# A change to a kernel

A Trainium2 kernel in Tile. Each change is traced through the code before it is run; then its result is given, and at the end why.

## The inputs

From the reference program:

~~~python
D_MODEL = 1024
BATCH = 1
SEQ = 1024
DEPTH = 2
N_EVEN = (DEPTH + 1) // 2
N_ODD = DEPTH // 2
MIX_WIDTH = D_MODEL
A_WIDTH = MIX_WIDTH // 2
A_GROUPS = 4
A_GROUP_DIM = A_WIDTH // A_GROUPS
CHUNK = 128
B_WIDTH = MIX_WIDTH - A_WIDTH
POOL_WINDOWS = (2, 4, 8, 16)
B_GROUPS = len(POOL_WINDOWS)
B_GROUP_DIM = B_WIDTH // B_GROUPS
C_HEADS = 4
C_QK_DIM = 64
C_V_DIM = 2 * C_QK_DIM
C_WIDTH = C_HEADS * C_V_DIM
C_QK_WIDTH = C_HEADS * 2 * C_QK_DIM
Q_BLOCK = 128
D_WIDTH = MIX_WIDTH - C_WIDTH
CONV_WIDTH = 3
REL_BUCKETS = 32
REL_MAX_DIST = 128
D_FF = 4 * D_MODEL
EPS = 1e-6
EVEN_IN = 2 * A_WIDTH + B_WIDTH
ODD_IN = 2 * C_QK_WIDTH + C_WIDTH + 3 * D_WIDTH
kernel_name = "hybrid_gmlp_pool_diffattn_shortconv"
_drawn_inputs = setup_inputs
def setup_inputs(seed: int = 0) -> dict:
    key = jax.random.key(seed)
    ks = jax.random.split(key, 20)
    nrm = lambda k, shape, scale: jax.random.normal(k, shape, jnp.float32) * scale
    gain = lambda k, shape: 1.0 + 0.05 * jax.random.normal(k, shape, jnp.float32)
    return {
        "x": nrm(ks[0], (BATCH, SEQ, D_MODEL), 1.0),
        "rel_bias_table": nrm(ks[1], (REL_BUCKETS, C_HEADS), 0.5),
        "norm_g": gain(ks[2], (DEPTH, 4, D_MODEL)),
        "even_w_in": nrm(ks[3], (N_EVEN, D_MODEL, EVEN_IN), D_MODEL ** -0.5),
        "even_ln_g": gain(ks[4], (N_EVEN, A_WIDTH)),
        "even_ln_b": nrm(ks[5], (N_EVEN, A_WIDTH), 0.02),
        "even_spatial_w": nrm(ks[6], (N_EVEN, A_GROUPS, CHUNK, CHUNK), CHUNK ** -0.5),
        "even_spatial_b": gain(ks[7], (N_EVEN, A_GROUPS, CHUNK)),
        "even_pool_w": nrm(ks[8], (N_EVEN, B_GROUPS, B_GROUP_DIM, B_GROUP_DIM), B_GROUP_DIM ** -0.5),
        "even_pool_scale": gain(ks[9], (N_EVEN, B_WIDTH)),
        "even_w_out": nrm(ks[10], (N_EVEN, MIX_WIDTH, D_MODEL), MIX_WIDTH ** -0.5),
        "odd_w_in": nrm(ks[11], (N_ODD, D_MODEL, ODD_IN), D_MODEL ** -0.5),
        "odd_lambda": nrm(ks[12], (N_ODD, 4, C_QK_DIM), 0.1),
        "odd_subln_g": gain(ks[13], (N_ODD, C_V_DIM)),
        "odd_conv_w": nrm(ks[14], (N_ODD, CONV_WIDTH, D_WIDTH), CONV_WIDTH ** -0.5),
        "odd_w_out": nrm(ks[15], (N_ODD, MIX_WIDTH, D_MODEL), MIX_WIDTH ** -0.5),
        "ffn_w1": nrm(ks[16], (DEPTH, D_MODEL, D_FF), D_MODEL ** -0.5),
        "ffn_w2": nrm(ks[17], (DEPTH, D_FF, D_MODEL), D_FF ** -0.5),
    }
def setup_inputs(seed=0):
    import zlib
    import numpy as np
    out = dict(_drawn_inputs(seed))
    spreads = {}
    factors = {'even_ln_g': 3.444, 'even_ln_b': 7.781, 'odd_lambda': 3.384, 'odd_subln_g': 3.964}
    for name, (base, spread) in spreads.items():
        noise = np.random.default_rng([zlib.crc32(name.encode()), seed]).standard_normal(out[name].shape)
        drawn = base * np.exp(spread * noise) if base else spread * noise
        out[name] = __import__('jax').numpy.asarray(drawn.astype(out[name].dtype))
    for name, factor in factors.items():
        out[name] = (out[name] * factor).astype(out[name].dtype)
    return out
~~~

## The kernel

This version passes the check below. Parts that the changes do not touch are left out, as marked.

~~~python
import heapq
import math
from contextlib import ExitStack
import numpy as np
import concourse.bass as bass
import concourse.tile as tile
from concourse import mybir
from concourse.masks import make_identity
from concourse._compat import with_exitstack
F32 = mybir.dt.float32
F32R = mybir.dt.float32r
BF16 = mybir.dt.bfloat16
AF = mybir.ActivationFunctionType
ALU = mybir.AluOpType
AX = mybir.AxisListType
P = 128
S = 1024
DM = 1024
EPS = 1e-6
NSLOT = 50
NEG = -1e30
WINDOWS = (2, 4, 8, 16)
LAMBDA_INIT = 0.8 - 0.6 * math.exp(-0.3 * 1)
SCALE = 64 ** -0.5
class Slots:
    def __init__(self, pool, n):
        self.pool = pool
        self.free = list(range(n))
        self.cool = [0.0] * n
        self.k = None
        self.n = 0
        self.low = n
        self.live = {}
    def get(self, shape, dtype, name):
        if not self.free:
            raise RuntimeError(f"out of SBUF slots at {name}: {sorted(self.live.values())}")
        i = min(self.free, key=lambda j: self.cool[j])
        self.free.remove(i)
        self.low = min(self.low, len(self.free))
        self.n += 1
        self.live[i] = name
        t = self.pool.tile(shape, dtype, tag=f"s{i}", name=f"{name}_{self.n}")
        return Slot(self, i, t)
class Slot:
    def __init__(self, owner, i, t):
        self.owner, self.i, self.t = owner, i, t
    def put(self, after=0.0):
        o = self.owner
        o.free.append(self.i)
        o.cool[self.i] = o.k.clock + after
        del o.live[self.i]
        self.t = None
class Bank:
    def __init__(self, k, i, t):
        self.k, self.i, self.t = k, i, t
    def put(self):
        self.k.banks.append(self.i)
        self.t = None
class Unit:
    def __init__(self, src, ready=None):
        self.src, self.ready = src, ready
        self.raw = self.hi = self.lo = None
        self.state = 0
        self.t_load = 0.0
class Weights:
    def __init__(self, k):
        self.k = k
        self.units = []
        self.nl = self.ns = 0
        self.live = 0
        self.cap = 4
        self.ahead = 2
        self.rate = 1
        self.reserve = 0
    def add(self, src, ready=None):
        u = Unit(src, ready)
        self.units.append(u)
        return u
    def load(self, pieces=1):
        u = self.units[self.nl]
        u.raw = self.k.slots.get([P, 1024], F32, "raw")
        for j in range(pieces):
            f = slice(j * 1024 // pieces, (j + 1) * 1024 // pieces)
            self.k.nc.sync.dma_start(u.raw.t[:, f], u.src[:, f])
        u.t_load = self.k.clock
        u.state = 1
        self.nl += 1
# ... lines 88 to 101 left out
    def pump(self):
        for _ in range(self.rate):
            self.pump1()
    def pump1(self):
        if (self.ns < self.nl and self.live < self.cap and self.k.clock - self.units[self.ns].t_load >= 4.0
                and len(self.k.slots.free) >= 2 + self.reserve):
            self.split()
        while (self.nl < len(self.units) and self.nl - self.ns < self.ahead and len(self.k.slots.free) >= 1 + self.reserve
               and self.live + self.nl - self.ns <= self.cap
               and (self.units[self.nl].ready is None or self.units[self.nl].ready())):
            self.load()
    def use(self, u):
        while u.state < 2:
            if self.ns == self.nl:
                nxt = self.units[self.nl]
                assert nxt.ready is None or nxt.ready()
                self.load()
            self.split()
        return u
    def done(self, u):
        u.hi.put()
        u.lo.put()
        self.live -= 1
class Trunk:
    def __init__(self, ctx, tc, a):
# ... lines 127 to 130 left out
        self.small = ctx.enter_context(tc.tile_pool(name="small", bufs=1))
        self.tiny = ctx.enter_context(tc.tile_pool(name="tiny", bufs=5))
        self.slots = Slots(ctx.enter_context(tc.tile_pool(name="slots", bufs=1)), NSLOT)
        self.slots.k = self
        self.psp = ctx.enter_context(tc.tile_pool(name="psp", bufs=1, space=bass.MemoryType.PSUM))
        self.banks = list(range(8))
        dram = ctx.enter_context(tc.tile_pool(name="dram", bufs=1, space=bass.MemoryType.DRAM))
        self.hd = [dram.tile([S, DM], F32, name=f"hd{i}") for i in range(3)]
        self.ydd = dram.tile([2, 2, P, S], F32, name="ydd")
        self.skew = dram.tile([4, P * 384], F32, name="skew")
        self.W = Weights(self)
        self.ydone = {}
        self.xn = [[[None] * 4 for _ in range(2)] for _ in range(2)]
        self.xready = [[False, False], [False, False]]
        self.pend = {}
        self.xr = {}
        self.hs = [dram.tile([7, 4, P, 2048], F32, name=f"hs{i}") for i in range(2)]
    def later(self, dt, fn):
        self.seq += 1
        heapq.heappush(self.q, (self.clock + dt, self.seq, fn))
    def step(self):
        while self.q and self.q[0][0] <= self.clock:
            heapq.heappop(self.q)[2]()
        self.W.pump()
    def pe(self, us):
        self.clock += us
    def wait(self, cond):
        while not cond():
            t, _, fn = heapq.heappop(self.q)
            self.clock = max(self.clock, t)
            fn()
    def ps(self, name="ps"):
        b = self.banks.pop(0)
        self.banks.append(b)
        return self.psp.tile([P, 512], F32, tag=f"ps{b}", name=name)
    def hold(self, name):
        b = self.banks.pop(0)
        return Bank(self, b, self.psp.tile([P, 512], F32, tag=f"ps{b}", name=name))
    def tn(self, n, name):
        return self.tiny.tile([P, n], F32, tag=name, name=name)
    def bcast(self, ap, n, offset=0):
        return bass.AP(tensor=ap.tensor, offset=ap.offset + offset, ap=[[0, P], [1, n]])
    def gain(self, layer, j):
        s = self.slots.get([P, DM], F32, "gain")
        self.nc.gpsimd.dma_start(s.t, self.bcast(self.a["norm_g"], DM, (layer * 4 + j) * DM))
        return s
    def setup(self):
        nc, a = self.nc, self.a
        self.ident = self.small.tile([P, P], F32, name="ident")
        self.junk = self.small.tile([P, DM], BF16, name="junk")
        self.gcol = self.small.tile([P, 64], F32, name="gcol")
        nc.scalar.dma_start(self.gcol, a["gcol"])
        nc.vector.memset(self.junk[:, :512], 0.0)
        nc.scalar.copy(self.junk[:, 1000:1001], self.junk[:, :1])
        ps = self.ps("warm")
        for _ in range(12):
            nc.tensor.matmul(ps, self.junk[:, :P], self.junk[:, :512], start=True, stop=True)
        make_identity(nc, self.ident)
        self.mhalf = self.small.tile([P, 1], F32, name="mhalf")
        nc.vector.memset(self.mhalf, -0.5)
        self.r0 = self.small.tile([P, 8], F32, name="r0")
    def rstd(self, ms, name):
        r = self.tn(1, name)
        self.nc.gpsimd.tensor_tensor(r, ms, self.mhalf, op=ALU.pow)
        return r
    def mm3(self, ps, ah, al, bh, bl, start, stop, more=False):
        mm = self.nc.tensor.matmul
        mm(ps, ah, bh, start=start, stop=False, skip_group_check=more)
        mm(ps, ah, bl, start=False, stop=False, skip_group_check=more)
        mm(ps, al, bh, start=False, stop=stop, skip_group_check=more)
    def split_to(self, hi, lo, ps, scale=None):
        nc = self.nc
        if scale is None:
            nc.scalar.copy(hi, ps)
            nc.vector.tensor_tensor(lo, ps, hi.bitcast(F32), op=ALU.subtract)
        else:
            nc.scalar.activation(hi, ps, AF.Copy, scale=scale)
            nc.vector.scalar_tensor_tensor(lo, ps, scale, hi.bitcast(F32), op0=ALU.mult, op1=ALU.subtract)
    def square(self, acc, ap, scale=1.0 / 32):
        self.nc.scalar.activation(self.junk[:, :ap.shape[-1]], ap, AF.Square, scale=scale, accum_out=acc)
    def pre_norm(self, i, h, norm, ht):
        nc = self.nc
        ms = self.tn(1, "prem")
        self.square(ms, ht)
        nc.vector.tensor_scalar(ms, ms, EPS, None, op0=ALU.add)
        r = self.rstd(ms, "prer")
        def fin():
            x = self.slots.get([P, DM], F32, "x")
            nc.scalar.activation(x.t, ht, AF.Copy, scale=r[:, 0:1])
            h.put()
            self.pend[i] = x
            if all(j in self.pend for j in (i, i ^ 1)):
                self.later(3.0, lambda: self.pair(i // 4, (i % 4) // 2, norm))
        self.later(2.0, fin)
    def pair(self, tg, j, norm):
        nc = self.nc
        ts = [self.pend.pop(tg * 4 + 2 * j + t) for t in range(2)]
        sl = slice(j * 256, j * 256 + 256)
        for cp in range(4):
            if norm in (2, 6):
                if not self.xready[tg][1 - j]:
                    self.xr[cp // 2, tg, cp % 2] = self.slots.get([P, 2, 512], F32, "xr")
            elif not self.xready[tg][1 - j]:
                for hl in range(2):
                    self.xn[tg][hl][cp] = self.slots.get([P, 2, 512], F32R, "xn")
            bank = self.ps("tp")
            for c in range(2):
                for t in range(2):
                    o = (c * 2 + t) * P
                    f = (cp * 2 + c) * P
                    nc.tensor.transpose(bank[:, o:o + P], ts[t].t[:, f:f + P], self.ident)
            for c in range(2):
                g = self.gcol[:, norm * 8 + cp * 2 + c:norm * 8 + cp * 2 + c + 1]
                src = bank[:, c * 256:c * 256 + 256]
                if norm in (2, 6):
                    dst = self.xr[cp // 2, tg, cp % 2].t[:, c, sl]
                    if c:
                        nc.vector.tensor_scalar(dst, src, g, None, op0=ALU.mult)
                    else:
                        nc.scalar.activation(dst, src, AF.Copy, scale=g)
                else:
                    self.split_to(self.xn[tg][0][cp].t[:, c, sl], self.xn[tg][1][cp].t[:, c, sl], src, scale=g)
        self.pe(16 * 0.11)
        for t in ts:
            t.put()
        self.xready[tg][j] = True
    def free_xn(self, tg):
        for hl in range(2):
            for cp in range(4):
                self.xn[tg][hl][cp].put()
                self.xn[tg][hl][cp] = None
        self.xready[tg] = [False, False]
    def need_x(self, tg, j):
        self.wait(lambda: self.xready[tg][j])
    def xa(self, tg, hl, kc):
        return self.xn[tg][hl][kc // 2].t[:, kc % 2, :]
    def post(self, i, gpost, hsrc, hdst, norm=None, yslot=None, flat=False):
        nc = self.nc
        h = self.slots.get([P, DM], F32, "h")
        nc.gpsimd.dma_start(h.t, hsrc[i * P:(i + 1) * P, :])
        y = self.slots.get([P, DM], F32, "y") if yslot is None else yslot
        yt = y.t.rearrange("p a b -> p (a b)") if flat else y.t
        acc = self.tn(3, "post")
        seen = []
        def half(j, p):
            if j is None:
                p = p.rearrange("p a b -> p (a b)")
                self.square(acc[:, 0:1], p)
                nc.vector.tensor_tensor(yt, p, gpost.t, op=ALU.mult)
                nc.vector.tensor_scalar(acc[:, 2:3], acc[:, 0:1], EPS, None, op0=ALU.add)
            else:
                sl = slice(j * 512, j * 512 + 512)
                self.square(acc[:, j:j + 1], p)
                nc.vector.tensor_tensor(yt[:, sl], p, gpost.t[:, sl], op=ALU.mult)
                seen.append(j)
                if len(seen) < 2:
                    return
                nc.vector.tensor_scalar(acc[:, 2:3], acc[:, 0:1], acc[:, 1:2], EPS, op0=ALU.add, op1=ALU.add)
            r = self.rstd(acc[:, 2:3], "postr")
            self.later(2.0, lambda: fin(r))
        def fin(r):
            if norm is None:
                for j, eng in enumerate((nc.sync, nc.scalar)):
                    sl = slice(j * 512, j * 512 + 512)
                    nc.vector.scalar_tensor_tensor(yt[:, sl], yt[:, sl], r[:, 0:1], h.t[:, sl], op0=ALU.mult, op1=ALU.add)
                    eng.dma_start(hdst[i * P:(i + 1) * P, sl], yt[:, sl])
                h.put()
                y.put()
                return
            nc.vector.scalar_tensor_tensor(yt, yt, r[:, 0:1], h.t, op0=ALU.mult, op1=ALU.add)
            h.put()
            nc.gpsimd.dma_start(hdst[i * P:(i + 1) * P, :], yt)
            self.pre_norm(i, y, norm, yt)
        return half
    def proj(self, u, tg, name):
        self.step()
        self.W.use(u)
        uh = u.hi.t.rearrange("p (k m) -> p k m", k=8)
        ul = u.lo.t.rearrange("p (k m) -> p k m", k=8)
        ps = self.ps(name)
        for kc in range(8):
            self.mm3(ps, uh[:, kc, :], ul[:, kc, :], self.xa(tg, 0, kc), self.xa(tg, 1, kc), kc == 0, kc == 7)
        self.pe(24 * 0.216)
        return ps
    def proj_tok(self, us, i, name):
        self.step()
        tg, sl = i // 4, slice((i % 4) * P, (i % 4) * P + P)
        ps = self.ps(name)
        for kc in range(8):
            u = self.W.use(us[kc // 2])
            f = slice((kc % 2) * 512, (kc % 2) * 512 + 512)
            self.mm3(ps, self.xa(tg, 0, kc)[:, sl], self.xa(tg, 1, kc)[:, sl], u.hi.t[:, f], u.lo.t[:, f],
                     kc == 0, kc == 7)
        self.pe(24 * 0.216)
        return ps
    def out_proj(self, i, us, yt, order, take):
        for half in range(2):
            self.step()
            ps = self.ps("op")
            f = slice(half * 512, half * 512 + 512)
            for n, c in enumerate(order):
                u = self.W.use(us[c])
                self.mm3(ps, yt(c, 0, i), yt(c, 1, i), u.hi.t[:, f], u.lo.t[:, f], n == 0, n == 7)
            self.pe(24 * 0.216)
            take(half, ps[:, :])
    def even(self, us):
        nc, a, W, sl = self.nc, self.a, self.W, self.slots
        rx = [[sl.get([P, 2, 512], F32, "rx") for _ in range(4)] for _ in range(2)]
        def load_x(tg, kc):
            nc.sync.dma_start(rx[tg][kc // 2].t[:, kc % 2, :], a["xT"][kc, :, tg * 512:tg * 512 + 512])
        def split_x(tg, kc):
            if kc % 2 == 0:
                for hl in range(2):
                    self.xn[tg][hl][kc // 2] = sl.get([P, 2, 512], F32R, "xn")
            c = kc % 2
            self.split_to(self.xn[tg][0][kc // 2].t[:, c, :], self.xn[tg][1][kc // 2].t[:, c, :],
                          rx[tg][kc // 2].t[:, c, :], scale=self.gcol[:, kc:kc + 1])
            if c:
                rx[tg][kc // 2].put()
        xs = {}
        def load_tok(i):
            xs[i] = sl.get([P, DM], F32, "x")
            nc.sync.dma_start(xs[i].t, a["x"][i * P:(i + 1) * P, :])
        def stat(i):
            ms = self.tn(1, "xm")
            self.square(ms, xs[i].t)
            nc.vector.tensor_scalar(ms, ms, EPS, None, op0=ALU.add)
            nc.gpsimd.tensor_tensor(self.r0[:, i:i + 1], ms, self.mhalf, op=ALU.pow)
            xs.pop(i).put()
        for kc in range(8):
            load_x(0, kc)
            if kc == 0:
                W.load(2)
            if kc and kc % 2 == 0:
                W.load()
        cs = sl.get([P, 1024], F32, "lnc")
        nc.gpsimd.dma_start(cs.t[:, :512], self.bcast(a["ln_g"], 512))
        nc.gpsimd.dma_start(cs.t[:, 512:], self.bcast(a["ln_b"], 512))
        wsb = sl.get([P, 8, P], F32, "wsb")
        nc.gpsimd.dma_start(wsb.t[:, :4, :], a["ws"])
        nc.gpsimd.dma_start(wsb.t[:, 4:, :], bass.AP(tensor=a["bs"].tensor, offset=a["bs"].offset,
                                                    ap=[[0, P], [P, 4], [1, P]]))
        pw = sl.get([P, 8, P], F32, "pw")
        nc.gpsimd.dma_start(pw.t[:, :4, :], a["pool_w"])
        nc.gpsimd.dma_start(pw.t[:, 4, :], a["tril"])
        nc.gpsimd.dma_start(pw.t[:, 5, :4], a["pool_scale"])
        nc.gpsimd.dma_start(pw.t[:, 6, :64], self.bcast(a["cfix"], 64))
        v = [None] * 4
        vdone = [0]
        rB = sl.get([P, S], F32, "rB")
        def row_factors(tg):
            ps = self.ps("rB")
            for n in range(4):
                col = self.r0[:, tg * 4 + n:tg * 4 + n + 1]
                lhs = bass.AP(tensor=col.tensor, offset=col.offset, ap=[col.ap[0], [0, P]])
                nc.tensor.matmul(ps[:, n * P:n * P + P], lhs, self.ident, start=True, stop=True)
            self.pe(0.9)
            nc.scalar.copy(rB.t[:, tg * 512:tg * 512 + 512], ps)
        for kc in range(8):
            load_x(1, kc)
        for i in range(4):
            load_tok(i)
        banks = [self.ps("pv") for _ in range(4)]
        for kc in range(8):
            if kc == 0:
                W.split(2, between=lambda: split_x(0, 0))
            else:
                if kc % 2 == 0:
                    W.split()
                split_x(0, kc)
            u = us["v"][kc // 2]
            f = slice((kc % 2) * 512, (kc % 2) * 512 + 512)
            for i in range(4):
                t = slice(i * P, i * P + P)
                self.mm3(banks[i], self.xa(0, 0, kc)[:, t], self.xa(0, 1, kc)[:, t], u.hi.t[:, f], u.lo.t[:, f],
                         kc == 0, kc == 7)
            self.pe(12 * 0.216)
            if kc >= 4:
# ... lines 409 to 421 left out
        for g in range(4):
            nc.vector.tensor_tensor(wsb.t[:, g, :], wsb.t[:, g, :], pw.t[:, 4, :], op=ALU.mult)
        for i in range(4, 8):
            self.later(1.5 * (i - 4), lambda i=i: self.ev_tile(i, banks[i], v, cs, vdone))
        self.later(3.0, lambda: row_factors(1))
        for u in us["v"]:
            W.done(u)
        W.cap = 4
        yt = [[None] * 2 for _ in range(8)]
        for g in range(4):
            pt = sl.get([P, S], F32, "p")
            for tg in range(2):
                ps = self.proj(us["p"][g], tg, "pp")
                ts = slice(tg * 512, tg * 512 + 512)
                nc.vector.tensor_tensor(pt.t[:, ts], ps, rB.t[:, ts], op=ALU.mult)
            W.done(us["p"][g])
            self.later(1.0, lambda g=g, pt=pt: self.pool_mix(g, pt, pw, yt))
        self.wait(lambda: vdone[0] == 8)
        def unit_u(g, tg):
            ps = self.proj(us["u"][g], tg, "pu")
            ut = sl.get([P, 2, 512], F32, "u")
            nc.vector.tensor_tensor(ut.t[:, 0, :], ps, rB.t[:, tg * 512:tg * 512 + 512], op=ALU.mult)
            nc.scalar.activation(ut.t[:, 0, :], ut.t[:, 0, :], AF.Gelu_apprx_tanh)
            mx = self.ps("mix")
# ... lines 446 to 449 left out
            self.pe(4 * 0.22)
            bb = wsb.t[:, 4 + g, :]
            bb = bass.AP(tensor=bb.tensor, offset=bb.offset, ap=[bb.ap[0], [0, 4], [1, P]])
            nc.vector.tensor_tensor(ut.t[:, 1, :].rearrange("p (n t) -> p n t", n=4),
                                    mx[:, :].rearrange("p (n t) -> p n t", n=4), bb, op=ALU.add)
            nc.vector.tensor_tensor(ut.t[:, 1, :], ut.t[:, 1, :], ut.t[:, 0, :], op=ALU.mult)
            yt[g][tg] = sl.get([P, 2, 512], F32R, "ya")
            self.split_to(yt[g][tg].t[:, 0, :], yt[g][tg].t[:, 1, :], ut.t[:, 1, :])
            ut.put()
            if g == 3:
                self.free_xn(tg)
                v[2 * tg].put()
                v[2 * tg + 1].put()
                W.cap += 4
                W.rate, W.ahead = 2, 4
            if tg:
                W.done(us["u"][g])
        for g, tg in ((0, 0), (1, 0), (0, 1), (2, 0), (1, 1), (3, 0), (2, 1), (3, 1)):
            unit_u(g, tg)
        cs.put()
        rB.put()
        self.wait(lambda: all(yt[c][tg] is not None for c in range(8) for tg in range(2)))
        wsb.put()
        pw.put()
        gpost = self.gain(0, 1)
        W.cap = 7
        def y(c, hl, i):
            return yt[c][i // 4].t[:, hl, (i % 4) * P:(i % 4) * P + P]
        for i in range(8):
            self.out_proj(i, us["o"], y, list(range(8)), self.post(i, gpost, a["x"], self.hd[0], norm=2))
            if i >= 5:
                self.early(0, i - 5)
            if i % 4 == 3:
                for c in range(8):
                    yt[c][i // 4].put()
        for u in us["o"]:
            W.done(u)
        self.gpost = gpost
    def ev_tile(self, i, ps, v, cs, vdone):
        nc = self.nc
        if i % 2 == 0:
            v[i // 2] = self.slots.get([P, 2, 512], F32, "v")
        vt = v[i // 2].t[:, i % 2, :]
        acc = self.tn(2, "vacc")
        nc.scalar.activation(vt, ps, AF.Gelu_apprx_tanh, scale=self.r0[:, i:i + 1], accum_out=acc[:, 0:1])
        nm = self.tn(1, "vnm")
        nc.vector.tensor_scalar(nm, acc[:, 0:1], -1.0 / 512, None, op0=ALU.mult)
        nc.scalar.activation(self.junk[:, :512], vt, AF.Square, bias=nm[:, 0:1], accum_out=acc[:, 1:2])
        def fin():
            ms = self.tn(1, "vms")
            nc.vector.tensor_scalar(ms, acc[:, 1:2], 1.0 / 512, EPS, op0=ALU.mult, op1=ALU.add)
            r = self.rstd(ms, "vr")
            def fin2():
                nc.vector.scalar_tensor_tensor(vt, vt, nm[:, 0:1], cs.t[:, :512], op0=ALU.add, op1=ALU.mult)
                nc.vector.scalar_tensor_tensor(vt, vt, r[:, 0:1], cs.t[:, 512:], op0=ALU.mult, op1=ALU.add)
                vdone[0] += 1
            self.later(1.0, fin2)
        self.later(1.5, fin)
    def pool_mix(self, g, pt, pw, yt):
        nc, w = self.nc, WINDOWS[g]
        cur, k = pt, 1
        other = [self.slots.get([P, S], F32, "pa"), self.slots.get([P, S], F32, "pb")]
        while k < w:
            nxt = other[0]
            other = other[::-1]
            nc.vector.tensor_tensor(nxt.t[:, k:], cur.t[:, k:], cur.t[:, :S - k], op=ALU.add)
            nc.vector.tensor_copy(nxt.t[:, :k], cur.t[:, :k])
            cur, k = nxt, 2 * k
        nc.vector.tensor_tensor(cur.t[:, :16], cur.t[:, :16], pw.t[:, 6, g * 16:g * 16 + 16], op=ALU.mult)
        nc.vector.scalar_tensor_tensor(cur.t, cur.t, 1.0 / w, pt.t, op0=ALU.mult, op1=ALU.subtract)
        pt.put()
        (other[0] if other[0] is not cur else other[1]).put()
        def fin():
            for tg in range(2):
                ps = self.ps("pm")
                nc.tensor.matmul(ps, pw.t[:, g, :], cur.t[:, tg * 512:tg * 512 + 512], start=True, stop=True)
                self.pe(0.86)
                yt[4 + g][tg] = self.slots.get([P, 2, 512], F32R, "yb")
                self.split_to(yt[4 + g][tg].t[:, 0, :], yt[4 + g][tg].t[:, 1, :], ps, scale=pw.t[:, 5, g:g + 1])
            cur.put()
        self.later(8.0, fin)
    def load(self, t, src):
        self.nc.sync.dma_start(t, src)
    def raw_w1(self, layer, q):
        r = [self.slots.get([P, 1024], F32, f"w1r{m}") for m in range(2)]
        for m in range(2):
            self.load(r[m].t, self.a["w1"][layer, 2 * q + m])
        return r
    def split_slot(self, hi, lo, src):
        self.nc.scalar.copy(hi, src)
        self.nc.vector.tensor_tensor(lo, src, hi.bitcast(F32), op=ALU.subtract)
    EARLY, HELD = 6, 4
    def early(self, layer, step):
        if step == 0:
            self.W.cap = -1
            self.w1q = {q: {} for q in range(16)}
            self.w1q[0]["raw"] = self.raw_w1(layer, 0)
            self.early_load(layer, 1)
        elif step == 1:
            self.w1_plain(0)
            self.early_plain(1)
    def early_load(self, layer, q):
        r = self.w1q[q]["r0"] = self.slots.get([P, 1024], F32, "w1r0")
        self.load(r.t, self.a["w1"][layer, 2 * q])
    def early_plain(self, q):
        self.w1_plain(q, self.w1q[q]["r0"])
        self.w1q[q].pop("r0").put()
    def w1_plain(self, q, raw=None):
        d = self.w1q[q]
        d["h0"] = self.slots.get([P, 1024], F32R, "w1h0")
        d["l0"] = self.slots.get([P, 1024], F32R, "w1l0")
        self.split_slot(d["h0"].t, d["l0"].t, (raw or d["raw"][0]).t)
    def w1_sums(self, q):
# ... lines 563 to 566 left out
        lo, hi = slice(0, 512), slice(512, 1024)
        r0, r1 = (x.t for x in d["raw"])
        va, vb = d["va"].t, d["vb"].t
        tt(va[:, hi], r1[:, lo], r1[:, hi], op=ALU.add)
        tt(vb[:, lo], va[:, hi], r0[:, lo], op=ALU.subtract)
        tt(vb[:, hi], r0[:, hi], vb[:, lo], op=ALU.subtract)
        tt(va[:, lo], r0[:, lo], r1[:, lo], op=ALU.subtract)
        d["raw"][0].put()
    def w1_split(self, q, n):
        d = self.w1q[q]
        d["hs" + n] = self.slots.get([P, 1024], F32R, "w1hs" + n)
        d["s" + n] = self.slots.get([P, 1024], F32R, "w1s" + n)
        self.split_slot(d["hs" + n].t, d["s" + n].t, d["v" + n].t)
        d["v" + n].put()
    def w1_a22(self, q):
        d = self.w1q[q]
        d["x"] = self.slots.get([P, 1024], F32R, "w1x")
        x = d["x"].t
        self.split_slot(x[:, :512], x[:, 512:], d["raw"][1].t[:, 512:])
        d["raw"][1].put()
    def x_split(self, v, keep=False):
        hl = [[self.slots.get([P, 2, 512], F32R, "xb") for _ in range(2)] for _ in range(2)]
        for j in range(2):
            self.split_slot(hl[0][j].t, hl[1][j].t, v[j].t)
            if not keep:
                v[j].put()
        return hl
    def x_plain(self, dh):
        return self.x_split([self.xr[dh, 0, j] for j in range(2)], True)
# ... lines 596 to 600 left out
        def sub(d, x, y):
            for j in range(2):
                tt(d[j].t, x[j].t, y[j].t, op=ALU.subtract)
# ... lines 604 to 619 left out
    def mlp(self, layer, hsrc, hdst):
        self.mlp_up(layer).run(hsrc, hdst)
# ... lines 622 to 639 left out
    def mlp_up(self, layer):
        nc, sl = self.nc, self.slots
        NQ, EARLY = 16, self.EARLY
        tt = nc.vector.tensor_tensor
        self.xb = {}
        Q = [dict() for _ in range(NQ)]
        def copy_u(q, j, bank):
            nc.scalar.copy(Q[q]["u"].t[:, j, :], bank.t)
        def relu2(ap, src):
            nc.scalar.activation(ap, src, AF.Relu)
            nc.scalar.activation(ap, ap, AF.Square)
# ... lines 651 to 668 left out
        def refill(q):
            d = Q[q]
            d["A"] = self.hold("pA")
            x = self.xb["b11"][0][0].t[:, 0, :]
            nc.tensor.matmul(d["A"].t, x[:, :P], x, start=True, stop=True)
            nc.scalar.copy(d["A"].t, d["x0"].t[:, 1, :])
        def p6(q):
            Q[q]["u"] = sl.get([P, 2, 512], F32, "u")
            self.prod1(Q[q]["A"], q, "sb", 0, "t2", False)
            copy_u(q, 1, Q[q]["A"])
        def p5(q):
            Q[q]["C"] = self.hold("pC")
            self.prod1(Q[q]["C"], q, "sa", 1, "t1", True)
        def p7(q):
            d = Q[q]
            self.prod1(d["A"], q, "sa", 0, "t3", False)
            for n in ("sa", "hsa"):
                self.w1q[q][n].put()
            copy_u(q, 0, d["A"])
            d["x1"] = sl.get([P, 2, 512], F32, "hx1")
            c22 = d["x1"].t[:, 1, :]
            tt(c22, d["C"].t, d["u"].t[:, 0, :], op=ALU.add)
            relu2(c22, c22)
        def p4(q):
            d = Q[q]
            self.prod1(d["A"], q, "x", 0, "t4", False)
            self.w1q[q]["x"].put()
            relu2(d["x0"].t[:, 1, :], d["A"].t)
            d["A"].put()
            store(q, 0, "x0")
        def p3(q):
            d = Q[q]
            self.prod1(d["C"], q, "sb", 1, "b22", False)
            for n in ("sb", "hsb"):
                self.w1q[q][n].put()
            c12 = d["x1"].t[:, 0, :]
            tt(c12, d["C"].t, d["u"].t[:, 1, :], op=ALU.add)
            d["C"].put()
            relu2(c12, c12)
        def store(q, j, n):
            r = slice((q % 4) * 512, (q % 4) * 512 + 512)
            nc.gpsimd.dma_start(self.hs[layer][j:j + 2, q // 4, :, r].rearrange("j p f -> p j f"), Q[q][n].t)
        def sums(q):
            d = Q[q]
# ... lines 713 to 722 left out
            store(q, 4, "x2")
            nc.gpsimd.dma_start(self.hs[layer][6, g, :, r], d["u"].t[:, 1, :])
            self.later(8.0, lambda: [d[n].put(0.0 if n == "x0" else 6.0) for n in ("x0", "x1", "x2", "u")])
        self.wait(lambda: self.xready[0] == [True, True])
        self.xb["b11"] = self.x_plain(0)
        self.xb["b21"] = self.x_plain(1)
# ... lines 729 to 733 left out
        for q in range(2, EARLY):
# ... lines 735 to 738 left out
            if q + 2 < EARLY:
                self.early_load(layer, q + 2)
        self.wait(lambda: self.xready[1] == [True, True])
        self.xready = [[False, False], [False, False]]
        self.gpost.put()
# ... lines 744 to 805 left out
    def bias_tables(self):
        nc, a = self.nc, self.a
        t = self.slots.get([P, 1024], F32, "oh")
        nc.gpsimd.dma_start(t.t[:33, :384], a["onehot"])
        nc.vector.memset(t.t[32:33, 384:388], NEG)
        nc.gpsimd.dma_start(t.t[:32, 384:388], a["rel_table"])
        r = self.slots.get([P, 2, 512], F32, "rr")
        self.bt = self.slots.get([P, 4, 256], F32, "bt")
        for h in range(4):
# ... lines 815 to 819 left out
            nc.vector.tensor_copy(r.t[:, h % 2, :384], ps[:, :384])
            nc.gpsimd.dma_start(self.skew[h, :].rearrange("(p f) -> p f", p=P), r.t[:, h % 2, :384])
            sk = self.skew[h, :]
            nc.gpsimd.dma_start(self.bt.t[:, h, :],
                                bass.AP(tensor=sk.tensor, offset=sk.offset + 127, ap=[[383, P], [1, 256]]))
        t.put()
        r.put()
    def consts_odd(self):
        nc, a = self.nc, self.a
        c = self.small.tile([P, 160], F32, name="oddc")
# ... lines 830 to 832 left out
        t = self.slots.get([P, 1024], F32, "lt")
        nc.gpsimd.dma_start(self.sg, self.bcast(a["subln_g"], 128))
        nc.gpsimd.dma_start(self.cw, a["conv_w"])
        nc.gpsimd.dma_start(t.t[:, :256], self.bcast(a["lam"], 256))
        nc.vector.tensor_scalar(self.sg, self.sg, 1.0 - LAMBDA_INIT, None, op0=ALU.mult)
        for j in range(2):
            nc.vector.tensor_tensor(t.t[:, 256 + 64 * j:320 + 64 * j], t.t[:, 128 * j:128 * j + 64],
                                    t.t[:, 128 * j + 64:128 * j + 128], op=ALU.mult)
            nc.vector.tensor_reduce(c[:, 144 + j:145 + j], t.t[:, 256 + 64 * j:320 + 64 * j], axis=AX.X, op=ALU.add)
        nc.scalar.activation(c[:, 146:148], c[:, 144:146], AF.Exp)
# ... lines 843 to 845 left out
    def odd(self, us, hsrc, hdst):
# ... lines 847 to 872 left out
        def vt(i):
            ps = self.proj_tok(us["v"], i, "v")
            if i % 2 == 0:
                self.V[i // 2] = sl.get([P, 2, 512], F32, "V")
            nc.scalar.copy(self.V[i // 2].t[:, i % 2, :], ps)
# ... lines 878 to 892 left out
        def conv(c, which, tg):
# ... lines 894 to 899 left out
            elif which == "xin":
                z = cz[c].t
                nc.vector.tensor_tensor(z[:, ts], z[:, ts], ps, op=ALU.mult)
            else:
                z = cz[c].t
# ... lines 905 to 907 left out
                w = [self.cw[:, c * 3 + j:c * 3 + j + 1] for j in range(3)]
                nc.vector.tensor_scalar(y[:, ts], z[:, ts], w[2], None, op0=ALU.mult)
                for d in (1, 2):
                    lo = max(tg * 512, d)
                    r = slice(lo, tg * 512 + 512)
                    rs = slice(lo - d, tg * 512 + 512 - d)
                    nc.vector.scalar_tensor_tensor(y[:, r], z[:, rs], w[2 - d], y[:, r], op0=ALU.mult, op1=ALU.add)
                nc.vector.tensor_tensor(y[:, ts], y[:, ts], ps, op=ALU.mult)
                nc.gpsimd.dma_start(self.ydd[tg, c // 2, :, (c % 2) * 512:(c % 2) * 512 + 512], y[:, ts])
                if tg == 1:
                    cz.pop(c).put()
                    cz.pop((c, 1)).put()
                self.ydone[tg, c] = True
            if tg == 1:
                W.done(us[which][c])
        both = lambda w, j: [(w, j, 0), (w, j, 1)]
        phases = [both("cg", 0) + both("xin", 0) + both("bg", 0) + both("cg", 1) + both("q", 1) + both("k", 1),
                  both("xin", 1) + both("bg", 1) + both("cg", 2) + both("xin", 2) + both("q", 2) + both("k", 2),
# ... lines 926 to 948 left out
        def y(c, hl, i):
            if c < 4:
                return self.yc[c, i // 4].t[:, hl, (i % 4) * P:(i % 4) * P + P]
            u = W.use(us["yd"][i // 4, (c - 4) // 2])
            o = (c % 2) * 512 + (i % 4) * P
            return (u.hi if hl == 0 else u.lo).t[:, o:o + P]
        def partial(i, half, cs):
            self.step()
            ps = self.ps("op")
            f = slice(half * 512, half * 512 + 512)
            for n, c in enumerate(cs):
                ys = y(c, 0, i), y(c, 1, i)
                u = W.use(us["o"][c])
                self.mm3(ps, *ys, u.hi.t[:, f], u.lo.t[:, f], n == 0, n == 3)
            self.pe(12 * 0.216)
            return ps, f
# ... lines 965 to 975 left out
        for i in range(4):
            if n < 8:
                self.att(3, n)
                n += 1
            self.wait(lambda: self.att_done(3, i))
            take = self.post(i, gpost, hsrc, hdst, norm=6, yslot=part[i])
            for half in range(2):
                ps, f = partial(i, half, (0, 1, 2, 3))
# ... lines 984 to 988 left out
        for i in range(4, 8):
            self.wait(lambda: self.att_done(3, i))
            self.out_proj(i, us["o"], y, [4, 5, 6, 7, 0, 1, 2, 3], self.post(i, gpost, hsrc, hdst, norm=6))
            if i >= 5:
                self.early(1, i - 5)
# ... lines 994 to 999 left out
    def att_done(self, h, i):
        return (h, i) in self.finished
    finished = None
    def att(self, h, i):
# ... lines 1004 to 1009 left out
        L = (i + 1) * P
# ... lines 1011 to 1045 left out
                o = mx[:, m * nk + j:m * nk + j + 1]
                if b is None:
                    nc.vector.tensor_reduce(o, ap, axis=AX.X, op=ALU.max)
                else:
                    nc.vector.tensor_tensor_reduce(ap, ap, b, 1.0, -3e38, ALU.add, ALU.max, o)
        nm = self.tn(2, "nm")
        if nk > 1:
            nc.vector.tensor_reduce(nm, mx[:, :2 * nk].rearrange("p (m k) -> p m k", m=2), axis=AX.X, op=ALU.max)
            nc.vector.tensor_scalar(nm, nm, -SCALE, None, op0=ALU.mult)
        else:
            nc.vector.tensor_scalar(nm, mx[:, :2], -SCALE, None, op0=ALU.mult)
        sm = self.tn(4, "sm")
        for m in range(2):
            for kb in range(tg + 1):
                n = 512 if kb < tg else (r + 1) * P
                nc.scalar.activation(e[m][:, kb * 512:kb * 512 + n], banks[m, kb][:, :n], AF.Exp, scale=SCALE,
                                     bias=nm[:, m:m + 1], accum_out=sm[:, kb * 2 + m:kb * 2 + m + 1])
        def mix():
            if tg:
                nc.vector.tensor_tensor(sm[:, :2], sm[:, :2], sm[:, 2:4], op=ALU.add)
            rc = self.tn(2, "rc")
            nc.vector.reciprocal(rc, sm[:, :2])
            c = self.tn(1, "cc")
            nc.vector.scalar_tensor_tensor(c, sm[:, 0:1], rc[:, 1:2], self.nlam, op0=ALU.mult, op1=ALU.mult)
            nc.vector.scalar_tensor_tensor(e[0][:, :L], e[1][:, :L], c[:, 0:1], e[0][:, :L],
                                           op0=ALU.mult, op1=ALU.add)
            if tg:
                es[1].put()
            self.later(2.5, lambda: tr(rc))
        def tr(rc):
            at = self.slots.get([P, S], F32, "at")
            for b0 in range(0, i + 1, 4):
                nb = min(4, i + 1 - b0)
                ps = self.ps("at")
                for b in range(nb):
                    nc.tensor.transpose(ps[:, b * P:b * P + P], e[0][:, (b0 + b) * P:(b0 + b + 1) * P], self.ident)
                nc.scalar.copy(at.t[:, b0 * P:(b0 + nb) * P], ps[:, :nb * P])
                self.pe(nb * 0.11)
            es[0].put()
            self.later(3.0, lambda: pv(rc, at))
        def pv(rc, at):
            ps = self.ps("pv")
            for b in range(i + 1):
                nc.tensor.matmul(ps[:, :P], at.t[:, b * P:b * P + P], self.V[b // 2].t[:, b % 2, h * P:h * P + P],
                                 start=b == 0, stop=b == i)
            self.pe(0.22 * (i + 1))
            at.put()
            ss = self.tn(1, "oss")
            nc.scalar.activation(self.junk[:, :P], ps[:, :P], AF.Square, scale=rc[:, 0:1], accum_out=ss)
            ms = self.tn(1, "oms")
            nc.vector.tensor_scalar(ms, ss, 1.0 / 128, EPS, op0=ALU.mult, op1=ALU.add)
            rs = self.rstd(ms, "ors")
            o = self.tiny.tile([P, P], F32, tag="o", name="o", bufs=2)
            def fin():
                nc.vector.tensor_tensor(rs, rs, rc[:, 0:1], op=ALU.mult)
                nc.vector.scalar_tensor_tensor(o, ps[:, :P], rs[:, 0:1], self.sg, op0=ALU.mult, op1=ALU.mult)
                self.later(2.5, lambda: out(o))
            self.later(2.5, fin)
        def out(o):
            if (h, tg) not in self.yc:
                self.yc[h, tg] = self.slots.get([P, 2, 512], F32R, "yc")
            ps = self.ps("ot")
            nc.tensor.transpose(ps[:, :P], o, self.ident)
            self.pe(0.11)
            y = self.yc[h, tg].t
            s_ = slice(r * P, r * P + P)
            self.split_to(y[:, 0, s_], y[:, 1, s_], ps[:, :P])
            self.finished.add((h, i))
            if all((h, j) in self.finished for j in range(8)):
                for t in range(2):
                    self.qT.pop((h, t)).put()
                    self.kT.pop((h, t)).put()
                self.kl.pop(h).put()
                if h == 3:
                    for s in self.V:
                        s.put()
                    self.bt.put()
        self.later(5.0, mix)
class Down:
    ORDER = (1, 6, 7, 4, 5, 3, 2)
    HJ = {1: 0, 2: 1, 7: 2, 4: 3, 5: 4, 6: 5, 3: 6}
    OUT = {1: (0, 0), 6: (0, 1), 7: (4, 1), 4: (4, 0), 5: (4, 1), 3: (0, 1), 2: (0, 0)}
    def __init__(self, k, layer):
        self.k, self.layer = k, layer
        self.seq = [(g, i) for g in range(4) for i in self.ORDER]
        self.H, self.Wd, self.B, self.T = {}, {}, {}, {}
        self.acc, self.banks = {}, {}
        self.todo = []
        self.ready = 0
        self.begun = 0
        self.loaded = 0.0
    def pair(self, name, dt=F32R):
        return [self.k.slots.get([P, 2, 512], dt, name) for _ in range(2)]
    def load_h(self, n):
        if n >= len(self.seq) or n in self.H:
            return
        g, i = self.seq[n]
        self.H[n] = self.pair("hr", F32)
        self.loaded = self.k.clock
        for j in range(2):
            self.k.load(self.H[n][j].t.rearrange("p a b -> p (a b)"),
                        self.k.hs[self.layer][self.HJ[i], g, :, j * 1024:j * 1024 + 1024])
    def load_w(self, g, kn):
        if g > 3:
            return
        self.B[g, kn] = self.pair("w2r", F32)
        self.loaded = self.k.clock
        b = (kn // 10 - 1) * 2 + kn % 10 - 1
        for j in range(2):
            self.k.load(self.B[g, kn][j].t.rearrange("p a b -> p (a b)"),
                        self.k.a["w2"][self.layer, g, b, :, j * 1024:j * 1024 + 1024])
    def tt(self, dst, a, b, op):
        return [lambda j=j: self.k.nc.vector.tensor_tensor(dst[j].t, a[j].t, b[j].t, op=op) for j in range(2)]
    def sub(self, dst, a, b):
        return self.tt(dst, a, b, ALU.subtract)
    @staticmethod
    def put(slots):
        for s in slots:
            s.put()
    def split(self, hl, v, keep=False):
        def one(j):
            self.k.split_slot(hl[0][j].t, hl[1][j].t, v[j].t)
            if not keep:
                v[j].put()
        return [lambda j=j: one(j) for j in range(2)]
    def prep(self, n):
        g, i = self.seq[n]
        T, B = self.T, self.B
# ... lines 1174 to 1193 left out
        elif i == 5:
            T[1] = B.pop((g, 12))
            b11 = B.pop((g, 11))
            steps += self.sub(T[1], T[1], b11)
            steps.append(lambda: self.put(b11))
            steps += self.split(wl, T.pop(1))
            self.load_w(g + 1, 11)
# ... lines 1201 to 1205 left out
    def one_ready(self):
        self.ready += 1
    AHEAD, LAND = 2, 8.0
    def step(self, n, most):
        while n > 0:
            if not self.todo:
                if (self.begun >= len(self.seq) or self.begun > most
                        or (self.begun > most - self.AHEAD + 1
                            and (len(self.k.slots.free) < 14 or self.k.clock - self.loaded < self.LAND))):
                    return
                self.todo = self.prep(self.begun)
                self.begun += 1
            self.todo.pop(0)()
            n -= 1
    def finish(self, m):
        while self.ready <= m:
            self.step(1, m + self.AHEAD - 1)
    def run(self, hsrc, hdst):
        k, acc, seq = self.k, self.acc, self.seq
        nc, W = k.nc, k.W
        last = self.layer == 1
        norm = None if last else 4
        take = {}
        for i in range(8):
            acc[i] = k.slots.get([P, 2, 512], F32, f"acc{i}")
        def out(i):
            k.post(i, gain, hsrc, hdst, norm=norm, yslot=acc[i], flat=True)(None, acc[i].t)
        for n, (g, i) in enumerate(seq):
            end = g == 3
# ... lines 1235 to 1241 left out
            for tb in range(4):
                k.step()
                o = acc[base + tb].t[:, j, :]
                key = (tb, "A" if i in (1, 6, 7, 4) else "C")
                fresh = i in (1, 5)
# ... lines 1247 to 1265 left out
                if i == 3:
                    nc.scalar.copy(bank.t, acc[tb].t[:, 0, :])
                if end and i == 3:
                    take[tb] = k.post(tb, gain, hsrc, hdst, norm=norm, yslot=acc[tb], flat=True)
                    take[tb](1, o)
                if end and i == 5:
                    k.later(0.5, lambda tb=tb: out(4 + tb))
            for s in ops:
                self.put(s)
        k.gpost = gain
        if last:
            k.wait(lambda: not k.q)
@with_exitstack
def trunk_kernel(ctx: ExitStack, tc: tile.TileContext, a, out):
    k = Trunk(ctx, tc, a)
    W = k.W
    ue = {}
    for name, src in (("v", "we_v"), ("p", "we_p"), ("u", "we_u")):
        ue[name] = [W.add(a[src][j]) for j in range(4)]
    ue["o"] = [W.add(a["we_o"][j]) for j in range(8)]
    uo = {n: [None] * 4 for n in ("q", "k", "cg", "xin", "bg")}
    uo["v"] = [W.add(a["wo_v"][j]) for j in range(4)]
    for n, j in (("q", 0), ("k", 0), ("cg", 0), ("xin", 0), ("bg", 0), ("cg", 1), ("q", 1), ("k", 1),
                 ("xin", 1), ("bg", 1), ("cg", 2), ("xin", 2), ("q", 2), ("k", 2),
                 ("bg", 2), ("q", 3), ("k", 3), ("cg", 3), ("xin", 3), ("bg", 3)):
        uo[n][j] = W.add(a["wo_" + n][j])
    uo["yd"], uo["o"] = {}, {}
    def add_yd(tg, cp):
        uo["yd"][tg, cp] = W.add(k.ydd[tg, cp], ready=lambda: (tg, 2 * cp) in k.ydone and (tg, 2 * cp + 1) in k.ydone)
    for cp in range(2):
        add_yd(0, cp)
        for j in (4 + 2 * cp, 5 + 2 * cp):
            uo["o"][j] = W.add(a["wo_o"][j])
    for j in range(4):
        uo["o"][j] = W.add(a["wo_o"][j])
    for cp in range(2):
        add_yd(1, cp)
    k.setup()
    k.even(ue)
    k.mlp(0, k.hd[0], k.hd[1])
    k.odd(uo, k.hd[1], k.hd[2])
    k.mlp(1, k.hd[2], out)
def _bucket(dist):
    nf = np.maximum(dist, 1).astype(np.float32)
    large = 16 + (np.log(nf / np.float32(16)) / np.float32(math.log(8.0)) * np.float32(16)).astype(np.int32)
    return np.where(dist < 16, dist, np.minimum(large, 31))
def _onehot():
    oh = np.zeros((33, 384), np.float32)
    for x in range(384):
        d = 255 - x
        if d < 0:
            oh[32, x] = 1.0
        else:
            oh[_bucket(np.array(d)), x] += 1.0 / SCALE
            oh[31, x] -= 1.0 / SCALE
    return oh
def _layout(i):
    c = lambda x: np.ascontiguousarray(x, dtype=np.float32)
    i = {k: np.asarray(v) for k, v in i.items()}
    def fmaj(w):
        n = w.shape[1] // 128
        return c(w.reshape(8, 128, n, 128).transpose(2, 1, 0, 3).reshape(n, 128, 1024))
    def tmaj(w):
        return c(w.reshape(4, 2, 128, 512).transpose(0, 2, 1, 3).reshape(4, 128, 1024))
# ... lines 1330 to 1354 left out
def kernel(**inputs):
    import concourse.bacc as _bacc
    import concourse.tile as _tile
    from concourse import mybir as _mybir
    from concourse.bass_utils import run_bass_kernel_spmd as _run
    nc = _bacc.Bacc("TRN2", target_bir_lowering=False, num_devices=1)
    arrays, args = {}, {}
    for name, arr in _layout(inputs).items():
        arrays[f"in_{name}_dram"] = arr
        args[name] = nc.dram_tensor(f"in_{name}_dram", arr.shape, _mybir.dt.from_np(arr.dtype),
                                    kind="ExternalInput").ap()
    out = nc.dram_tensor("out_0_dram", (S, DM), F32, kind="ExternalOutput").ap()
# ... lines 1367 to 1371 left out
~~~

## The check

Each version is built for the chip and then run in the instruction-level simulator with its race detector on. The run must end, and the outputs must be finite and agree with the reference within bounds. A version can fail by a data race, a semaphore race, a deadlock, NaN or inf, wrong values, a read of memory that it has not written, or a refusal by the build. The simulator fills memory that was never written with NaN and refuses most reads of bytes that still belong to an earlier tile. Tile gives a tile its slot at its first write; tiles of one tag take their slots in the order in which the code first writes them, while other ready work may be reordered; a deadlock over slots is found when the kernel is built.

## Change 1, to the kernel above

~~~diff
--- before.py
+++ after.py
@@ -186,12 +186,10 @@
         for _ in range(12):
             nc.tensor.matmul(ps, self.junk[:, :P], self.junk[:, :512], start=True, stop=True)
         make_identity(nc, self.ident)
-        self.mhalf = self.small.tile([P, 1], F32, name="mhalf")
-        nc.vector.memset(self.mhalf, -0.5)
         self.r0 = self.small.tile([P, 8], F32, name="r0")
-    def rstd(self, ms, name):
+    def rstd(self, ms, add, name):
         r = self.tn(1, name)
-        self.nc.gpsimd.tensor_tensor(r, ms, self.mhalf, op=ALU.pow)
+        self.nc.gpsimd.tensor_scalar(r, ms, add, -0.5, op0=ALU.add, op1=ALU.pow)
         return r
     def mm3(self, ps, ah, al, bh, bl, start, stop, more=False):
         mm = self.nc.tensor.matmul
@@ -212,8 +210,7 @@
         nc = self.nc
         ms = self.tn(1, "prem")
         self.square(ms, ht)
-        nc.vector.tensor_scalar(ms, ms, EPS, None, op0=ALU.add)
-        r = self.rstd(ms, "prer")
+        r = self.rstd(ms, EPS, "prer")
         def fin():
             x = self.slots.get([P, DM], F32, "x")
             nc.scalar.activation(x.t, ht, AF.Copy, scale=r[:, 0:1])
@@ -277,17 +274,17 @@
                 p = p.rearrange("p a b -> p (a b)")
                 self.square(acc[:, 0:1], p)
                 nc.vector.tensor_tensor(yt, p, gpost.t, op=ALU.mult)
-                nc.vector.tensor_scalar(acc[:, 2:3], acc[:, 0:1], EPS, None, op0=ALU.add)
+                r = self.rstd(acc[:, 0:1], EPS, "postr")
             else:
                 sl = slice(j * 512, j * 512 + 512)
                 self.square(acc[:, j:j + 1], p)
                 nc.vector.tensor_tensor(yt[:, sl], p, gpost.t[:, sl], op=ALU.mult)
                 seen.append(j)
                 if len(seen) < 2:
+                    nc.gpsimd.tensor_scalar(acc[:, j:j + 1], acc[:, j:j + 1], EPS, None, op0=ALU.add)
                     return
-                nc.vector.tensor_scalar(acc[:, 2:3], acc[:, 0:1], acc[:, 1:2], EPS, op0=ALU.add, op1=ALU.add)
-            r = self.rstd(acc[:, 2:3], "postr")
-            self.later(2.0, lambda: fin(r))
+                r = self.rstd(acc[:, 0:1], acc[:, 1:2], "postr")
+            self.later(2.0 if norm else 3.5, lambda: fin(r))
         def fin(r):
             if norm is None:
                 for j, eng in enumerate((nc.sync, nc.scalar)):
@@ -354,8 +351,7 @@
         def stat(i):
             ms = self.tn(1, "xm")
             self.square(ms, xs[i].t)
-            nc.vector.tensor_scalar(ms, ms, EPS, None, op0=ALU.add)
-            nc.gpsimd.tensor_tensor(self.r0[:, i:i + 1], ms, self.mhalf, op=ALU.pow)
+            nc.gpsimd.tensor_scalar(self.r0[:, i:i + 1], ms, EPS, -0.5, op0=ALU.add, op1=ALU.pow)
             xs.pop(i).put()
         for kc in range(8):
             load_x(0, kc)
@@ -497,8 +493,8 @@
         nc.scalar.activation(self.junk[:, :512], vt, AF.Square, bias=nm[:, 0:1], accum_out=acc[:, 1:2])
         def fin():
             ms = self.tn(1, "vms")
-            nc.vector.tensor_scalar(ms, acc[:, 1:2], 1.0 / 512, EPS, op0=ALU.mult, op1=ALU.add)
-            r = self.rstd(ms, "vr")
+            nc.vector.tensor_scalar(ms, acc[:, 1:2], 1.0 / 512, None, op0=ALU.mult)
+            r = self.rstd(ms, EPS, "vr")
             def fin2():
                 nc.vector.scalar_tensor_tensor(vt, vt, nm[:, 0:1], cs.t[:, :512], op0=ALU.add, op1=ALU.mult)
                 nc.vector.scalar_tensor_tensor(vt, vt, r[:, 0:1], cs.t[:, 512:], op0=ALU.mult, op1=ALU.add)
@@ -1093,8 +1089,8 @@
             ss = self.tn(1, "oss")
             nc.scalar.activation(self.junk[:, :P], ps[:, :P], AF.Square, scale=rc[:, 0:1], accum_out=ss)
             ms = self.tn(1, "oms")
-            nc.vector.tensor_scalar(ms, ss, 1.0 / 128, EPS, op0=ALU.mult, op1=ALU.add)
-            rs = self.rstd(ms, "ors")
+            nc.vector.tensor_scalar(ms, ss, 1.0 / 128, None, op0=ALU.mult)
+            rs = self.rstd(ms, EPS, "ors")
             o = self.tiny.tile([P, P], F32, tag="o", name="o", bufs=2)
             def fin():
                 nc.vector.tensor_tensor(rs, rs, rc[:, 0:1], op=ALU.mult)
~~~

### Trace

1. Hunks in order.
 - `setup`: drops the `mhalf` tile ([P,1], pool `small`) and its VectorE memset.
 - `rstd`: gains an `add` argument; GpSimd `tensor_tensor` pow becomes GpSimd `tensor_scalar` with add, then pow by -0.5; tag of `r` unchanged.
 - `pre_norm`: drops the VectorE EPS add on `ms`.
 - `post.half`: the joined branch uses `acc[:, 0:1]`; the split branch adds EPS on GpSimd in place to the first column seen, then calls `rstd` with column 1 as a pointer scalar; column 2 is no longer written; the delay is 2.0 or 3.5.
 - `stat`: one GpSimd op from `ms` to `r0[:, i]`.
 - `ev_tile`, `pv` in `att`: VectorE keeps only the multiply, EPS moves into `rstd`.

2. `mhalf`. Is anything left that reads it? The printed readers were the old `rstd` and the old `stat`, and both are rewritten. Parts of `unit_u`, `run` and others are left out, and no verdict is taken from them. Pool `small` shrinks, so space does not grow.

3. Signature. Printed callers are `self.rstd(ms, EPS, "prer")`, `self.rstd(acc[:, 0:1], EPS, "postr")`, `self.rstd(acc[:, 0:1], acc[:, 1:2], "postr")`, `(ms, EPS, "vr")` and `(ms, EPS, "ors")`. Each gives three arguments in the order ms, add, name. None of these still passes two.

4. Is the new instruction legal on GpSimd? Operands are `r` [P,1] F32 in `tiny`, `ms` or `acc` [P,1] F32 in `tiny`, and a pointer scalar `acc[:, 1:2]` [P,1] F32, all in SBUF. GpSimd has no PSUM access, so each source needs its memory checked: in `pv`, `ss` is a `tn` tile, though the square reads PSUM on ScalarE; in `post`, `p` may be PSUM but only ScalarE and VectorE touch it. No PSUM operand reaches GpSimd. The shape of the call, pointer for op0 and immediate for op1, is the one the old VectorE line used (`acc[:, 1:2], EPS`). Pow as an ALU op on this engine was issued by the old `tensor_tensor`. The Trainium skill does not list pow per instruction form, so a small doubt about the form stays open.

5. Arithmetic of the immediate form. `op0=ALU.add, op1=ALU.pow` gives (ms + EPS) ** -0.5. `pre_norm`: square with scale 1/32 over 1024 columns sums x²/1024, plus EPS, power -0.5: the old value. `stat` is the same. `ev_tile`: acc/512, rounded, then + EPS, same as mult then add. `pv`: ss/128, then + EPS, same.

6. `post` with halves in order 0, 1 (`out_proj`: `for half in range(2)`). First call, j=0: ScalarE writes acc[0], `seen=[0]`, length 1 < 2, GpSimd sets acc[0] = acc[0] + EPS, return. Second call, j=1: ScalarE writes acc[1], `seen=[0,1]`, GpSimd computes (acc[0]+EPS + acc[1]) ** -0.5. Correct.

7. `post` with the order 1, 0. In `Down`, ORDER ends 5, 3, 2 and OUT gives 3 -> (0,1), 2 -> (0,0). The printed `take[tb](1, o)` runs first, so acc[1] gets EPS. Then the later call with j=0 writes acc[0], and rstd computes acc[0] + (acc[1]+EPS). Is EPS lost or doubled in this order? No: the add uses index j of the first call only, and the second square goes to the other column. The call with j=0 is in a left-out line; whichever half comes second, both columns are written.

8. Joined path: `out(i)` calls `(None, acc[i].t)`. acc[0] is written by `self.square(acc[:, 0:1], p)` over the full 1024 columns and read directly with EPS. acc[1] is unread. Here `yt` and `p` are the same bytes; the square is issued before the multiply, and Tile orders that write after the read, as these lines are unmoved.

9. Is acc read before it is written? Column 2 is now never written, and its only reader `rstd(acc[:, 2:3], ...)` is gone. All columns read have a ScalarE accumulator writer first.

10. Ordering on GpSimd. The in-place add and the later pow both run on GpSimd, and the second reads what the first wrote. The Trainium skill's GPSIMD engine page warns that consecutive Pool instructions do not synchronise the cores when one reads partitions another core wrote. Here both cover partitions 0–127 with the same partition split, so core k reads its own 16 partitions. Tile also records the read after write on `acc` and emits the wait. The pointer scalar in order 1, 0 follows the same rule. ScalarE's write to the other column touches different bytes, and its write precedes the pow by a tracked dependency.

11. In-place hazard: output and input of the EPS add are the same single element per partition, so no partial overlap exists.

12. Removed VectorE ops and their waits. The old chain ScalarE -> VectorE -> GpSimd becomes ScalarE -> GpSimd. Did VectorE order something else? The `yt` multiply is an independent VectorE op, and `fin` reads `yt` on VectorE and `r` from GpSimd; both are tracked through tile accesses. In `stat`, `xs.pop(i).put()` frees a slot whose only reader there, the square, is recorded; the slot's next writer waits on that reader.

13. `later(2.0 if norm else 3.5, ...)`. Norm values printed are 2, 6, 4 and None; no 0 occurs, so 3.5 applies only to the last layer. Does the callback get lost? `if last: k.wait(lambda: not k.q)` drains the queue, so `fin` always runs and writes `out`.

14. Slots under the longer delay. Each pending `post` holds one `h` and one `acc{i}` for 1.5 more units of model time. Eight `acc` slots are already live from the start of `run`, so only `h` can add, and never more than eight in all. At g=3 the `load_w(g + 1, ...)` calls return on `g > 3` and `load_h`, at the last entry, on `n >= len(self.seq)`, so pressure falls there. The tail's exact total cannot be formed with `prep` partly left out; the growth is a few `h` slots among 50.

15. Tiny tags. `postr` has bufs=5. Could six be pending before the first `fin`? The finals come as four `out(4+tb)` after i=5 and four `take` completions after i=2, with all four token blocks of i=3 between them. Old entries reach their due time through `k.step()` during i=3. At most four new ones then wait, fewer than five. `post` acc tiles: four open from i=3 to i=2, last read in `half`; the `out` ones are read at once. Four fit in five. Even past five, `fin` of an older tile needs only its own r, h and `yt`, so no cycle with the newer write follows.

16. `r` versus in-place use in `pv`: `fin` multiplies `rs` by `rc` in place on VectorE after the GpSimd write. The tile and the order are unchanged.

17. Weighing. No printed line gives a wrong value, an unwritten read or an unordered access. The riskiest new access is the pointer scalar `acc[:, 1:2]` on GpSimd in `rstd(acc[:, 0:1], acc[:, 1:2], "postr")`, especially in order 1, 0. It is closed by `nc.gpsimd.tensor_scalar(acc[:, j:j + 1], acc[:, j:j + 1], EPS, ...)`, which writes that column earlier as a tracked access on the same partitions. The residual risks are the build accepting add-then-pow on that engine and the slot total in the tail. The forecast is that the version passes.

Verdict before the run: it passes the check (chance of passing: 88 in 100).

### Result

The version was refused by the build.

~~~text
AssertionError: tensor_scalar on nc.gpsimd: op0=add and op1=pow must each be one of bypass, add, subtract, mult, max, min, is_equal, is_gt, is_ge, is_le, is_lt, the Pool engine's TENSOR_SCALAR op set (neuron-cc: NCC_IXCG966 "Instruction engine check failed (Pool)"; a bit-vector op pair is a Vector-engine-only form there, NCC_IBIR766). not_equal and the bit-vector ops run on nc.vector.tensor_scalar; divide, pow, mod and abs_max on neither engine's tensor_scalar
  line 1364, in kernel: trunk_kernel(tc, args, out)
  line 1300, in trunk_kernel: k.even(ue)
  line 409, in even: stat(i)
  line 354, in stat: nc.gpsimd.tensor_scalar(self.r0[:, i:i + 1], ms, EPS, -0.5, op0=ALU.add, op1=ALU.pow)
~~~

## Trying a fix

The message refuses op0=add with op1=pow in a GpSimd tensor_scalar: pow is outside the Pool engine's set for that form. It stops at line 354 in stat, the first such call built, reached from line 409 in even; the later numbers are its callers. The change set this off by folding the old tensor_tensor power into that form, where step 4 left only a small doubt. The new rstd line has the same pair and would be refused next. A repair must issue the power as the GpSimd tensor_tensor that the passing version built, with a -0.5 operand, so mhalf returns. The add alone is in the permitted set and can stay on GpSimd. Mending rstd itself serves all five printed callers and keeps EPS off VectorE.

~~~diff
--- before.py
+++ after.py
@@ -187,8 +187,11 @@
             nc.tensor.matmul(ps, self.junk[:, :P], self.junk[:, :512], start=True, stop=True)
         make_identity(nc, self.ident)
+        self.mhalf = self.small.tile([P, 1], F32, name="mhalf")
+        nc.vector.memset(self.mhalf, -0.5)
         self.r0 = self.small.tile([P, 8], F32, name="r0")
     def rstd(self, ms, add, name):
         r = self.tn(1, name)
-        self.nc.gpsimd.tensor_scalar(r, ms, add, -0.5, op0=ALU.add, op1=ALU.pow)
+        self.nc.gpsimd.tensor_scalar(r, ms, add, None, op0=ALU.add)
+        self.nc.gpsimd.tensor_tensor(r, r, self.mhalf, op=ALU.pow)
         return r
     def mm3(self, ps, ah, al, bh, bl, start, stop, more=False):
@@ -352,5 +355,6 @@
             ms = self.tn(1, "xm")
             self.square(ms, xs[i].t)
-            nc.gpsimd.tensor_scalar(self.r0[:, i:i + 1], ms, EPS, -0.5, op0=ALU.add, op1=ALU.pow)
+            nc.gpsimd.tensor_scalar(self.r0[:, i:i + 1], ms, EPS, None, op0=ALU.add)
+            nc.gpsimd.tensor_tensor(self.r0[:, i:i + 1], self.r0[:, i:i + 1], self.mhalf, op=ALU.pow)
             xs.pop(i).put()
         for kc in range(8):
~~~

Both refused pairs become a permitted add and the earlier power form, with the same arithmetic. The sum and power use one column in place on the same partitions, and their dependencies are tracked. The restored mhalf occupies the space it had before. The remaining risks are the pointer scalar in the GpSimd add, which the build has not yet reached, and the h slots held longer by the 3.5 delay in the last layer. Both look small, so a pass is likely. Chance of passing: 87 in 100.

The patched version passed the check.

The run confirms that the build takes GpSimd adds, pointer scalar included, and that the values pass; the patched version was not run on a chip. The patch cures the fault but gives up the fused instruction and `mhalf`'s removal. "Must" is too strong: a `Sqrt` ACTIVATE with VectorE's reciprocal is another route. Only the power is in place, in `rstd` and in `stat`: each add reads its source and writes another tile, `r` or `r0[:, i:i + 1]`.

## Why change 1 failed

The build decides this case by an op set that belongs to one instruction form on one engine, and the rule comes from the refusal itself. The passing kernel was protected because its powers in `rstd` and `stat` were two-tensor instructions fed by `mhalf`, and its EPS adds were separate. No numerical or ordering fault is involved in this result.

On a chip. The build refuses this version, so no program exists and nothing reaches a chip.

The trace in hindsight. Step 4 went wrong. It wrote "Pow as an ALU op on this engine was issued by the old `tensor_tensor`" and carried that over to `tensor_scalar`, a different instruction with its own op set. Its remark that the call has the shape of the old VectorE line is true only of the operands: that line used `op0=ALU.add, op1=ALU.add`. It left "a small doubt", and step 17 then listed build acceptance as a residual risk while naming the pointer scalar as the riskiest access. The patched version keeps that pointer scalar and passes. Step 17 also said that the GpSimd EPS add writes column 1 before `rstd` reads it. That holds only in order 1, 0. In order 0, 1 the EPS add writes column 0, and column 1 is written only by ScalarE's square, which Tile tracks as well.

The printed code gave a hint: the passing kernel kept a [P,1] tile `mhalf` filled with -0.5 that the printed lines use only to feed `pow` through `tensor_tensor`, while other adds and multiplies used `tensor_scalar` with immediates. That is a sign, not a proof.

Step 15's claim that at most four `postr` entries wait is not shown by printed lines. It does not bear on this refusal.

To carry over. When a change moves an ALU op from `tensor_tensor` to `tensor_scalar`, check the op against the op set of that instruction on that engine; `pow` accepted in GpSimd `tensor_tensor` says nothing of `tensor_scalar`.
